# A change to a kernel

A Trainium2 kernel in Tile. Each change is traced through the code before it is run; then its result is given, and at the end why.

## The inputs

From the reference program:

~~~python
D_MODEL = 1024
BATCH = 1
SEQ = 512
DEPTH = 1
HEAD_DIM = 64
N_Q_HEADS = 8
N_KV_HEADS = 2
Q_PER_KV = N_Q_HEADS // N_KV_HEADS
ATTN_WIDTH = N_Q_HEADS * HEAD_DIM
KV_WIDTH = N_KV_HEADS * HEAD_DIM
WINDOW = 128
ATTN_BLOCK = WINDOW
ROPE_THETA = 10000.0
CONV_WIDTH = D_MODEL - ATTN_WIDTH
CONV_K = 3
IN_PROJ_WIDTH = ATTN_WIDTH + 2 * KV_WIDTH + 3 * CONV_WIDTH
SPLITS = (ATTN_WIDTH, ATTN_WIDTH + KV_WIDTH, ATTN_WIDTH + 2 * KV_WIDTH,
          ATTN_WIDTH + 2 * KV_WIDTH + CONV_WIDTH, ATTN_WIDTH + 2 * KV_WIDTH + 2 * CONV_WIDTH)
PEER_HEADS = 8
PEER_KEYS = 128
PEER_EXPERTS = PEER_KEYS * PEER_KEYS
PEER_TOPK = 16
PEER_QDIM = 256
PEER_HALF = PEER_QDIM // 2
PEER_CHUNK = 128
N_MOD = 6
EPS = 1e-6
NEG = -1e30
kernel_name = "hymba_swa_sink_shortconv_peer_adaln"
_drawn_inputs = setup_inputs
def setup_inputs(seed: int = 0) -> dict:
    key = jax.random.key(seed)
    ks = jax.random.split(key, 20)
    f32 = jnp.float32
    D = D_MODEL
    def nrm(k, shape, scale):
        return jax.random.normal(k, shape, f32) * scale
    return {
        "x": nrm(ks[0], (BATCH, SEQ, D), 1.0),
        "c": nrm(ks[1], (BATCH, D), 1.0),
        "positions": jnp.broadcast_to(jnp.arange(SEQ, dtype=jnp.int32)[None, :], (BATCH, SEQ)),
        "ada_w": nrm(ks[2], (DEPTH, D, N_MOD * D), 0.5 * D ** -0.5),
        "ada_b": nrm(ks[3], (DEPTH, N_MOD * D), 0.02),
        "norm1_g": 1.0 + nrm(ks[4], (DEPTH, D), 0.02),
        "w_in": nrm(ks[5], (DEPTH, D, IN_PROJ_WIDTH), D ** -0.5),
        "q_norm_g": 1.0 + nrm(ks[6], (DEPTH, HEAD_DIM), 0.02),
        "k_norm_g": 1.0 + nrm(ks[7], (DEPTH, HEAD_DIM), 0.02),
        "sinks": nrm(ks[8], (DEPTH, N_Q_HEADS), 0.5),
        "conv_w": nrm(ks[9], (DEPTH, CONV_K, CONV_WIDTH), CONV_K ** -0.5),
        "attn_out_g": 1.0 + nrm(ks[10], (DEPTH, ATTN_WIDTH), 0.02),
        "conv_out_g": 1.0 + nrm(ks[11], (DEPTH, CONV_WIDTH), 0.02),
        "w_out": nrm(ks[12], (DEPTH, D, D), D ** -0.5),
        "norm2_g": 1.0 + nrm(ks[13], (DEPTH, D), 0.02),
        "peer_wq": nrm(ks[14], (DEPTH, D, PEER_HEADS * PEER_QDIM), D ** -0.5),
        "peer_subkeys": nrm(ks[15], (DEPTH, PEER_HEADS, 2, PEER_KEYS, PEER_HALF), PEER_HALF ** -0.5),
        "peer_u": nrm(ks[16], (DEPTH, PEER_EXPERTS, D), D ** -0.5),
        "peer_v": nrm(ks[17], (DEPTH, PEER_EXPERTS, D), (PEER_HEADS * PEER_TOPK) ** -0.5),
    }
def setup_inputs(seed=0):
    import zlib
    import numpy as np
    out = dict(_drawn_inputs(seed))
    spreads = {}
    factors = {'norm1_g': 7.287,
     'q_norm_g': 8.0,
     'k_norm_g': 8.0,
     'sinks': 64.0,
     'attn_out_g': 8.0,
     'conv_out_g': 8.0,
     'norm2_g': 8.0,
     'peer_wq': 4.088,
     'peer_subkeys': 4.095,
     'peer_u': 4.596,
     'peer_v': 4.069}
    for name, (base, spread) in spreads.items():
        noise = np.random.default_rng([zlib.crc32(name.encode()), seed]).standard_normal(out[name].shape)
        drawn = base * np.exp(spread * noise) if base else spread * noise
        out[name] = __import__('jax').numpy.asarray(drawn.astype(out[name].dtype))
    for name, factor in factors.items():
        out[name] = (out[name] * factor).astype(out[name].dtype)
    return out
~~~

## The kernel

This version passes the check below. Parts that the changes do not touch are left out, as marked.

~~~python
import numpy as np
from contextlib import ExitStack
import concourse.bass as bass
import concourse.tile as tile
from concourse import mybir
F32 = mybir.dt.float32
F32R = mybir.dt.float32r
F16 = mybir.dt.float16
BF16 = mybir.dt.bfloat16
I32 = mybir.dt.int32
U32 = mybir.dt.uint32
AF = mybir.ActivationFunctionType
OP = mybir.AluOpType
X = mybir.AxisListType.X
PSUM = bass.MemoryType.PSUM
P = 128
T = 512
NCH = 4
D = 1024
DC = 8
ND = 3
TD = ND * P
HT = 32
TU = TD - HT
GT = T - TD
NEG = -1e30
EPS = 1e-6
NJ = 128
JG = 8
TB = 32
NB = TD // TB
GS = 32768.0
RING = 3
LOOK = 3
SPILL = 68
EARLY = 2
STB = 2
LD = 5
AHEAD = 7
LAST = 8
NR = 3
WHEN = (-1, 0, 2, 3)
PACE = (1.6, 4.4)
PLAN = ("q0 q1 k P2 M r0 V R P3 r1 q2 C00 r2 q3 T C01 M r3 M C02 A0 C10 M C11 A1 M C12 B0 C20 M M M A2 C21 B1 A3 "
        "C30 M C22 C31 C32 S B2 N B3 M M M")
SM = {}
_o = 0
for _n, _w in (("c", 8), ("ada_b", 48), ("n1g", 8), ("n2g", 8), ("qg", 1), ("kg", 1), ("ag", 4), ("cg", 4),
               ("cw", 12), ("sink", 8)):
    SM[_n] = (_o, _o + _w)
    _o += _w
NSM = _o
CS = {}
_o = 0
for _n, _w in (("ident", 128), ("iota", 128), ("invf", 1), ("blk", 128), ("perm", 128), ("mask", 256)):
    CS[_n] = (_o, _o + _w)
    _o += _w
NCS = _o
KEEP = 257
def constants():
    c = np.zeros((P, NCS), np.float32)
    r = np.arange(P)
    def put(name, a):
        c[:, CS[name][0]:CS[name][1]] = a
    put("ident", np.eye(P))
    put("blk", (r[:, None] // 64 == r[None, :] // 64))
    m = r[None, :]
    k = r[:, None]
    put("perm", np.where((m % 64 < 32) & (k == m + 32), -1.0, 0.0) + np.where((m % 64 >= 32) & (k == m - 32), 1.0, 0.0))
    kk = np.arange(256)[None, :]
    dist = r[:, None] + P - kk
    put("mask", np.where((dist >= 0) & (dist < P), 0.0, NEG))
    put("iota", np.broadcast_to(r[None, :], (P, P)))
    invf = (10000.0 ** -(np.arange(0, 64, 2) / 64.0)).astype(np.float32)
    put("invf", invf[r % 32][:, None])
    return c
def body(tc, p):
    nc = tc.nc
    es = ExitStack()
    def pool(name, bufs=1, **kw):
        st = ExitStack()
        return st.enter_context(tc.tile_pool(name=name, bufs=bufs, **kw)), st
    cp, cp_s = pool("cp")
    dp, dp_s = pool("dp", space=bass.MemoryType.DRAM)
    psm, psm_s = pool("psm", bufs=6, space=PSUM)
    psa, psa_s = pool("psa", bufs=2, space=PSUM)
    ld, ld_s = pool("ld")
    hl, hl_s = pool("hl")
    rt, rt_s = pool("rt", side="right")
    R2 = dict(tag="s2", bufs=3)
    tp, tp_s = pool("tp", side="right")
    T2 = dict(tag="t2", bufs=9)
    xp, xp_s = pool("xp", side="right")
    def bank(name):
        return psm.tile([P, 512], F32, tag="m", name=name)
    sm = cp.tile([P, NSM], F32, name="sm")
    nc.sync.dma_start(sm, p["small"])
    cst = cp.tile([P, KEEP], F32, name="cst")
    nc.sync.dma_start(cst, p["cst"][:, 0:KEEP])
    xT = xp.tile([P, DC, T], F32, name="xT")
    for k in range(0, DC, 2):
        nc.sync.dma_start(xT[:, k:k + 2, :], p["xT"][:, k:k + 2, :])
    def S(n, i=None, w=1):
        a, b = SM[n]
        return sm[:, a:b] if i is None else sm[:, a + i:a + i + w]
    def C(n):
        a, b = CS[n]
        return cst[:, a:b]
    ident = C("ident")
    ones = cp.tile([P, P], F32, name="ones")
    nc.vector.memset(ones, 1.0)
    eps = cp.tile([P, 1], F32, name="eps")
    nc.vector.memset(eps, EPS)
    eps64 = cp.tile([P, 1], F32, name="eps64")
    nc.vector.memset(eps64, 64 * EPS)
    iota1 = cp.tile([P, 32, 4], F16, name="iota1")
    nc.vector.tensor_copy(iota1.rearrange("p a b -> p (a b)"), C("iota"))
    iotaH = cp.tile([P, 8, 4], F16, name="iotaH")
    nc.vector.tensor_copy(iotaH, C("iota")[:, 0:P:16, None].to_broadcast([P, 8, 4]))
    iotaA = cp.tile([P, 16, 16], F16, name="iotaA")
    nc.vector.tensor_copy(iotaA, C("iota")[:, 0:16, None].to_broadcast([P, 16, 16]))
    mod = cp.tile([P, 48], F32, name="mod")
    s1 = cp.tile([P, 8], F32, name="s1")
    s2 = cp.tile([P, 8], F32, name="s2")
    csig = cp.tile([P, 8], F32, name="csig")
    ccol = cp.tile([P, 8], F32, name="ccol")
    nc.scalar.activation(csig, S("c"), AF.Exp, scale=-1.0)
    nc.vector.tensor_scalar_add(csig, csig, 1.0)
    nc.vector.reciprocal(csig, csig)
    nc.vector.tensor_mul(ccol, csig, S("c"))
    def rows_of(dst, cols):
        dg = ld.tile([P, 8, P], F32, tag="ld", bufs=LD, name="dg")
        nc.vector.tensor_mul(dg, ident[:, None, :].to_broadcast([P, 8, P]), cols[:, :, None].to_broadcast([P, 8, P]))
        for k in range(2):
            ps = psa.tile([P, 512], F32, tag="a", name="ro")
            nc.tensor.matmul(ps, ones, dg[:, 4 * k:4 * k + 4, :], start=True, stop=True)
            nc.scalar.activation(dst[:, k * 512:(k + 1) * 512], ps, AF.Copy)
    a1, a1_s = pool("a1")
    cact = a1.tile([P, D], F32, name="cact")
    rows_of(cact, ccol)
    cs2 = a1.tile([P, NCS - KEEP], F32, name="cs2")
    blk, perm, mask = (cs2[:, CS[n][0] - KEEP:CS[n][1] - KEEP] for n in ("blk", "perm", "mask"))
    mark = [None]
    def after(ins, mark):
        if mark is not None:
            tc.add_manual_dep(ins.ins, mark.ins.name, mybir.DependencyInfo(
                mybir.DependencyClass.Sync, mybir.DependencyReason.DATA), reason="pace")
    def split(h, l, f, by=nc.vector, when=None):
        nc.scalar.activation(h, f, AF.Copy)
        after(by.tensor_sub(l, f, h.bitcast(F32)), when)
    def load(src):
        raw = ld.tile([P, D], F32, tag="ld", bufs=LD, name="raw")
        nc.sync.dma_start(raw, src)
        return raw
    def parts(src, by=nc.vector, when=None):
        raw = load(src)
        h = hl.tile([P, D], F32R, tag="h", bufs=4, name="hi")
        l = hl.tile([P, D], F32R, tag="l", bufs=4, name="lo")
        split(h, l, raw, by, when)
        return h, l
    def weights_of(src, by=nc.vector, when=None):
        h, l = parts(src.rearrange("p a b -> p (a b)"), by, when)
        return (lambda k: h[:, k * P:(k + 1) * P]), (lambda k: l[:, k * P:(k + 1) * P])
    def mm3(ps, w, rh, rl, ks=range(DC), k0=0, k1=DC - 1):
        wh, wl = w
        for k in ks:
            nc.tensor.matmul(ps, wh(k), rh(k), start=(k == k0), stop=False)
            nc.tensor.matmul(ps, wh(k), rl(k), start=False, stop=False)
            mark[0] = nc.tensor.matmul(ps, wl(k), rh(k), start=False, stop=(k == k1))
    def ada(cols, mark=None):
        for b in cols:
            if mark is None:
                raw = load(p["ada"][b])
            else:
                raw = a1.tile([P, D], F32, tag="ada", bufs=2, name="ada")
                after(nc.sync.dma_start(raw, p["ada"][b]), mark)
            junk = rt.tile([P, D], BF16, name="junk", **R2)
            nc.vector.scalar_tensor_tensor(junk, raw, 1.0, cact, op0=OP.mult, op1=OP.mult,
                                           accum_out=mod[:, b:b + 1])
    def tmp(name):
        return tp.tile([P, T], F32, name=name, **T2)
    def squared(b, so_far=None):
        q = tmp("sq")
        nc.scalar.activation(q, b, AF.Square)
        if so_far is not None:
            nc.vector.tensor_add(q, q, so_far)
        return q
    def modulated(h, l, x, r, s, b):
        f = tmp("f")
        nc.vector.scalar_tensor_tensor(f, x, s, r, op0=OP.mult, op1=OP.mult)
        nc.scalar.activation(h, f, AF.Identity, bias=b)
        nc.vector.scalar_tensor_tensor(l, f, b, h.bitcast(F32), op0=OP.add, op1=OP.subtract)
        return f
    def square(ps, b, i, n, w=None):
        q = tmp("sq")
        nc.scalar.activation(q, b, AF.Square)
        nc.tensor.matmul(ps, ones if w is None else w, q, start=(i == 0), stop=(i == n - 1))
    def grouped(ps, q, first, last):
        for c in range(NCH):
            end = nc.tensor.matmul(ps[32 * c:32 * c + 32, 0:P], ones[:, 0:32], q[:, c * P:(c + 1) * P], start=first,
                                   stop=last)
        return end
    def grouped_root(ps, n):
        r = cp.tile([P, P], F32, tag="r", name="r", bufs=1)
        nc.scalar.activation(r, ps[:, 0:P], AF.Sqrt, scale=1.0 / n, bias=eps)
        nc.vector.reciprocal(r, r)
        return r
    spread_end = [None]
    def spread(r):
        ps = psa.tile([P, 512], F32, tag="a", name="rr")
        for c in range(NCH):
            spread_end[0] = nc.tensor.matmul(ps[:, c * P:(c + 1) * P], ident[:, 32 * c:32 * c + 1].to_broadcast([P, P]),
                                             r, start=True, stop=True)
        return ps
    def rstd(ps, n):
        r = tmp("rstd")
        nc.scalar.activation(r, ps, AF.Sqrt, scale=1.0 / n, bias=eps)
        nc.vector.reciprocal(r, r)
        return r
    modv = mod.rearrange("p (a k) -> p a k", a=6)
    adabv = S("ada_b").rearrange("p (a k) -> p a k", a=6)
    ps = bank("ss1")
    sq = None
    for k in range(DC):
        sq = squared(xT[:, k, :], sq)
    nc.tensor.matmul(ps, ones, sq, start=True, stop=True)
    r1 = rstd(ps, D)
    hH = a1.tile([P, DC, T], F32R, tag="hH", name="hH")
    hL = a1.tile([P, DC, T], F32R, tag="hL", name="hL")
    hh, hlo = (lambda k: hH[:, k, :]), (lambda k: hL[:, k, :])
    FIRST = (4, 5, 0, 1)
    pj, wj = {}, {}
    psr = [None]
    def ada_rows(r):
        if r % 2 == 0:
            psr[0] = psa.tile([P, 2, 2, P], F32, tag="a", name="psr")
        ps = psr[0][:, r % 2]
        for n in range(2):
            w = load(p["adaR"][r, n].rearrange("p a b -> p (a b)"))
            for i in range(4):
                kb = 4 * n + i
                nc.tensor.matmul(ps, ccol[:, kb:kb + 1].to_broadcast([P, P]), w[:, i * 256:(i + 1) * 256],
                                 start=(kb == 0), stop=(kb == DC - 1))
        return ps
    ORDER = (*range(DC - NR, DC), *range(DC - NR))
    def some_weights(m):
        for b, w in zip(FIRST, WHEN):
            if w == m:
                wj[b] = weights_of(p["w_in"][b])
    some_weights(-1)
    for m, k in enumerate(ORDER):
        if k < DC - NR:
            ada((k, 8 + k))
        else:
            ps = ada_rows(m)
            for q in range(2):
                pick = rt.tile([P, P], F32, tag="pick", name="pick", bufs=1)
                nc.vector.scalar_tensor_tensor(pick, ps[:, q, :], 1.0, ident, op0=OP.mult, op1=OP.mult,
                                               accum_out=modv[:, q, k:k + 1])
        nc.vector.tensor_add(modv[:, 0:2, k], modv[:, 0:2, k], adabv[:, 0:2, k])
        nc.vector.scalar_tensor_tensor(s1[:, k:k + 1], mod[:, 8 + k:9 + k], 1.0, S("n1g", k), op0=OP.add, op1=OP.mult)
        f = tmp("f")
        nc.vector.tensor_mul(f, xT[:, k, :], r1)
        nc.scalar.activation(f, f, AF.Identity, scale=s1[:, k:k + 1], bias=mod[:, k:k + 1])
        split(hH[:, k, :], hL[:, k, :], f)
        some_weights(m)
        if m == 4:
            nc.sync.dma_start(cs2, p["cst"][:, KEEP:])
    for b in FIRST:
        pj[b] = bank("pj")
    for k in ORDER:
        for b in FIRST:
            mm3(pj[b], wj[b], hh, hlo, [k], ORDER[0], ORDER[-1])
    pos = tmp("pos").bitcast(I32)
    nc.sync.dma_start(pos, p["pos"].partition_broadcast(P))
    cosT = a1.tile([P, T], F32, name="cosT")
    sinT = a1.tile([P, T], F32, name="sinT")
    ang = tmp("f")
    nc.vector.tensor_scalar_mul(ang, pos, C("invf"))
    nr = tmp("f2")
    MAGIC = 12582912.0
    nc.vector.tensor_scalar(nr, ang, float(1.0 / (2 * np.pi)), MAGIC, op0=OP.mult, op1=OP.add)
    nc.vector.tensor_scalar_sub(nr, nr, MAGIC)
    c1 = 6.28125
    c2 = float(np.float32(np.float16(2 * np.pi - c1)))
    c3 = float(np.float32(2 * np.pi - c1 - c2))
    for cc in (c1, c2, c3):
        nc.vector.scalar_tensor_tensor(ang, nr, -cc, ang, op0=OP.mult, op1=OP.add)
    nc.vector.tensor_scalar(ang, ang, 3.1415925, -3.1415925, op0=OP.min, op1=OP.max)
    nc.scalar.activation(sinT, ang, AF.Sin)
    nc.vector.scalar_tensor_tensor(nr, ang, -1.0, ang, op0=OP.mult, op1=OP.max)
    nc.vector.tensor_scalar(nr, nr, -1.0, float(np.pi / 2), op0=OP.mult, op1=OP.add)
    nc.scalar.activation(cosT, nr, AF.Sin)
    qT = a1.tile([P, 4, T], F32, name="qT")
    kT = a1.tile([P, T], F32, name="kT")
    vN = a1.tile([P, NCH, P], F32, name="vN")
    convT = a1.tile([P, 4, T], F32, name="convT")
    attnT = a1.tile([P, 4, T], F32, name="attnT")
    def proj(b):
        w = weights_of(p["w_in"][b])
        ps = bank("pj")
        mm3(ps, w, hh, hlo)
        return ps
    def qk0(ps):
        ss = bank("ss")
        square(ss, ps, 0, 1, blk)
        return ss
    ssq = psa.tile([P, NCH, 8], F32, tag="a", name="ssq")
    rq = a1.tile([P, NCH, 8], F32, name="rq")
    def q0(ps, b):
        qn = tmp("qn")
        nc.scalar.activation(qn, ps, AF.Identity, scale=S("qg"))
        q = tmp("sq")
        nc.scalar.activation(q, ps, AF.Square)
        for c in range(NCH):
            nc.tensor.matmul(ssq[:, c, b:b + 5:4], q[:, c * P:(c + 1) * P], blk[:, 0:65:64], start=True, stop=True)
        return qn
    def qk1(ps, ss, g):
        r = rstd(ss, 64)
        qn = tmp("qn")
        nc.vector.scalar_tensor_tensor(qn, ps, g, r, op0=OP.mult, op1=OP.mult)
        return qn
    def qk2(qn, dst):
        pr = bank("rot")
        nc.tensor.matmul(pr, perm, qn, start=True, stop=True)
        t2 = tmp("t2")
        nc.vector.tensor_mul(t2, pr, sinT)
        nc.vector.tensor_mul(qn, qn, cosT)
        nc.vector.tensor_add(dst, qn, t2)
    def attend1(n):
        k0 = 0 if n else P
        s = a1.tile([P, 8, 256], F32, tag="s", name="s", bufs=2)
        for b2 in range(2):
            pss = [bank("sc") for g in range(2)]
            for i in range(2):
                b = 2 * b2 + i
                for g, ps in enumerate(pss):
                    gp = slice(64 * g, 64 * g + 64)
                    nc.tensor.matmul(ps[:, i * 256 + k0:(i + 1) * 256], qT[gp, b, n * P:(n + 1) * P],
                                     kT[gp, (n - 1) * P + k0:(n + 1) * P], start=True, stop=True)
            for g, ps in enumerate(pss):
                for i in range(2):
                    h = 4 * g + 2 * b2 + i
                    nc.vector.scalar_tensor_tensor(s[:, h, k0:], ps[:, i * 256 + k0:(i + 1) * 256], rq[:, n, h:h + 1],
                                                   mask[:, k0:], op0=OP.mult, op1=OP.add)
        m = a1.tile([P, 8], F32, name="m", bufs=2)
        nc.vector.reduce_max(m, s[:, :, k0:], axis=X)
        nc.vector.tensor_max(m, m, S("sink"))
        nm = a1.tile([P, 8], F32, name="nm", bufs=2)
        nc.vector.tensor_scalar_mul(nm, m, -1.0)
        den = a1.tile([P, 8], F32, name="den", bufs=2)
        for h in range(8):
            nc.scalar.activation(s[:, h, k0:], s[:, h, k0:], AF.Exp, bias=nm[:, h:h + 1],
                                 accum_out=den[:, h:h + 1])
        es_ = a1.tile([P, 8], F32, name="es_", bufs=2)
        nc.vector.tensor_add(es_, S("sink"), nm)
        nc.scalar.activation(es_, es_, AF.Exp)
        nc.vector.tensor_add(den, den, es_)
        nc.vector.reciprocal(den, den)
        for h in range(8):
            nc.vector.tensor_scalar_mul(s[:, h, k0:], s[:, h, k0:], den[:, h:h + 1])
        return s
    def attend2(n, s):
        k0 = 0 if n else P
        po = bank("po")
        ptr, pT = {}, {}
        def turned(h):
            ptr = bank("pT")
            for kb in range(k0 // P, 2):
                nc.tensor.transpose(ptr[:, kb * P:(kb + 1) * P], s[:, h, kb * P:(kb + 1) * P], ident)
            pT[h] = a1.tile([P, 256], F32, tag="pT", name="pT", bufs=4)
            nc.scalar.activation(pT[h][:, k0:], ptr[:, k0:256], AF.Copy)
        def products(b):
            for kb in range(k0 // P, 2):
                for g in range(2):
                    gp = slice(64 * g, 64 * g + 64)
                    nc.tensor.matmul(po[gp, b * P:(b + 1) * P], vN[:, n - 1 + kb, gp],
                                     pT[b + 4 * g][:, kb * P:(kb + 1) * P], start=(kb == k0 // P), stop=(kb == 1))
        for b in range(4):
            turned(b)
            turned(b + 4)
            if b > 0:
                products(b - 1)
        products(3)
        nc.scalar.activation(attnT[:, :, n * P:(n + 1) * P], po.rearrange("p (a b) -> p a b", a=4), AF.Copy)
    cv = {}
    def conv(m, part):
        ps = proj(6 + 3 * m + part)
        if part == 0:
            cv[m] = tmp("cc")
            nc.scalar.activation(cv[m], ps, AF.Copy)
        elif part == 1:
            hb = a1.tile([P, T + 2], F32, tag="hb", name="hb", bufs=1)
            nc.vector.memset(hb[:, 0:2], 0.0)
            nc.vector.tensor_mul(hb[:, 2:], ps, cv[m])
            y = cv[m] = tmp("y")
            nc.vector.tensor_scalar_mul(y, hb[:, 0:T], S("cw", m))
            for k in (1, 2):
                nc.vector.scalar_tensor_tensor(y, hb[:, k:k + T], S("cw", 4 * k + m), y, op0=OP.mult, op1=OP.add)
        else:
            nc.vector.tensor_mul(convT[:, m, :], ps, cv.pop(m))
    rest = list(range(16, 48))
    def more_ada(n=2):
        ada(rest[:n], mark[0])
        del rest[:n]
    vT = tmp("vT")
    nc.scalar.activation(vT, pj[5], AF.Copy)
    kg = S("kg")
    def part_norm(ss, src, g, o):
        r = rstd(ss, 512)
        for k in range(4):
            f = tmp("f")
            nc.vector.scalar_tensor_tensor(f, src[:, k, :], S(g, k), r, op0=OP.mult, op1=OP.mult)
            split(mH[:, o + k, :], mL[:, o + k, :], f)
    py, wo = {}, {}
    mh, ml = (lambda k: mH[:, k, :]), (lambda k: mL[:, k, :])
    def out_half(b, half):
        if half == 0:
            wo[b] = weights_of(p["w_out"][b])
            py[b] = bank("py")
        mm3(py[b], wo[b], mh, ml, range(4 * half, 4 * half + 4))
    HEAD = 4
    sa, nq = {}, {}
    for step in PLAN.split():
        n = [int(x) for x in step[1:]]
        match step[0]:
            case "k":
                nk = qk1(pj[4], qk0(pj[4]), kg)
            case "q":
                nq[n[0]] = q0(pj[n[0]], n[0])
            case "P":
                pj[n[0]] = proj(n[0])
            case "V":
                pt = bank("vt")
                for c in range(NCH):
                    nc.tensor.transpose(pt[:, c * P:(c + 1) * P], vT[:, c * P:(c + 1) * P], ident)
                nc.scalar.activation(vN.rearrange("p a b -> p (a b)"), pt, AF.Copy)
            case "r":
                qk2(nq.pop(n[0]), qT[:, n[0], :])
            case "R":
                qk2(nk, kT)
            case "T":
                nc.scalar.activation(rq, ssq, AF.Sqrt, bias=eps64)
                nc.vector.reciprocal(rq, rq)
            case "A":
                sa[n[0]] = attend1(n[0])
            case "B":
                attend2(n[0], sa[n[0]])
            case "C":
                conv(*n)
            case "M":
                more_ada()
            case "S":
                ssc = bank("ssc")
                for k in range(4):
                    square(ssc, convT[:, k, :], k, 4)
            case "N":
                mH = a1.tile([P, DC, T], F32R, tag="hH", name="mH")
                mL = a1.tile([P, DC, T], F32R, tag="hL", name="mL")
                part_norm(ssc, convT, "cg", 0)
    ssa = bank("ssa")
    for k in range(4):
        square(ssa, attnT[:, k, :], k, 4)
    for b in range(HEAD):
        out_half(b, 0)
    part_norm(ssa, attnT, "ag", 4)
    ab = S("ada_b")
    nc.vector.tensor_add(mod[:, 16:24], mod[:, 16:24], ab[:, 16:24])
    x1s = dp.tile([NCH, P, D], F32, name="x1s")
    def turned(half, when, cs):
        out = []
        for c in cs:
            ps = bank("xt")
            for i in range(4):
                after(nc.tensor.transpose(ps[:, i * P:(i + 1) * P], xT[:, 4 * half + i, c * P:(c + 1) * P], ident),
                      when)
            out.append((half, c, ps))
        return out
    def stored(blocks, when, own=False):
        for half, c, ps in blocks:
            xn = rt.tile([P, 512], F32, name="xn", **R2) if own else tmp("xn")
            after(nc.scalar.activation(xn, ps, AF.Copy), when)
            nc.scalar.dma_start(x1s[c][:, half * 512:(half + 1) * 512], xn)
    nc.vector.tensor_add(mod[:, 24:40], mod[:, 24:40], ab[:, 24:40])
    nc.vector.scalar_tensor_tensor(s2, mod[:, 32:40], 1.0, S("n2g"), op0=OP.add, op1=OP.mult)
    ss2 = bank("ss2")
    sq = None
    for b in range(DC):
        if b >= HEAD:
            out_half(b, 0)
        out_half(b, 1)
        x = nc.vector.scalar_tensor_tensor(xT[:, b, :], py.pop(b), mod[:, 16 + b:17 + b], xT[:, b, :],
                                           op0=OP.mult, op1=OP.add)
        if b == DC - 2:
            x6 = x
        if 0 < b < DC - 1:
            sq = squared(xT[:, b - 1, :], sq)
        if b < 6:
            more_ada(3)
    some = turned(0, mark[0], range(2))
    sq = squared(xT[:, 6, :], sq)
    grouped(ss2, sq, True, False)
    end = grouped(ss2, squared(xT[:, 7, :]), False, True)
    some += turned(0, end, range(2, NCH))
    nc.vector.tensor_add(mod[:, 40:48], mod[:, 40:48], ab[:, 40:48])
    a1_s.close()
    pp, pp_s = pool("pp")
    h2H = pp.tile([P, DC, TU], F32R, name="h2H")
    h2L = pp.tile([P, DC, TU], F32R, name="h2L")
    slots = pp.tile([P, 5, TD], F16, name="slots")
    iT, jhT, jlT, g1T, g2T = (slots[:, k] for k in range(5))
    h2N = pp.tile([P, D], F32, name="h2N")
    hN = pp.tile([P, D], F32, name="hN")
    eH = pp.tile([P, HT], I32, name="eH")
    aH = pp.tile([P, HT], F32, name="aH")
    wN = pp.tile([P, P], F32, name="wN")
    sH = pp.tile([P, 16], F32, name="sH")[:, 0:1]
    nc.vector.memset(wN, 0.0)
    nc.vector.memset(sH, 1.0)
    up, up_s = pool("up")
    hx, hx_s = pool("hx")
    fH = hx.tile([P, DC, T], F32R, name="fH")
    fL = hx.tile([P, DC, T], F32R, name="fL")
    r2 = spread(grouped_root(ss2, D))
    stored(some, end)
    some = turned(1, spread_end[0], range(2))
    early = [(weights_of(p["wq"][b], when=x6 if b else None), bank("pq")) for b in range(EARLY)]
    for k in range(DC):
        modulated(fH[:, k, :], fL[:, k, :], xT[:, k, :], r2, s2[:, k:k + 1], mod[:, 24 + k:25 + k])
        for w, o in early:
            mm3(o, w, lambda k: fH[:, k, :], lambda k: fL[:, k, :], [k])
        if k == 0:
            first_piece = mark[0]
    begun = mark[0]
    stored(some, first_piece, True)
    stored(turned(1, first_piece, range(2, NCH)), first_piece, True)
    xp_s.close()
    tp_s.close()
    r4, r4_s = pool("r4", side="right")
    R4 = dict(tag="s4", bufs=6)
    rp, rp_s = pool("rp", side="right")
    Ad = dp.tile([SPILL // 2, P, 2, TU], F32, name="Ad")
    ring = {}
    lead = [0]
    ends = []
    free = [True]
    def first(by=nc.vector):
        j = lead[0]
        if j == NJ:
            return
        lead[0] += 1
        w = weights_of(p["uL"][j], by)
        ps = bank("pa")[:, 0:TU] if free[0] else psa.tile([P, TU], F32, tag="a", name="pa")
        mm3(ps, w, lambda k: h2H[:, k, :], lambda k: h2L[:, k, :])
        ends.append(mark[0])
        m, i = divmod(j, 2)
        if i == 0:
            ring[m] = up.tile([P, 2, TU], F32, name="sp", bufs=3) if j < SPILL else \
                rg.tile([P, 2, TU], F32, name="ge", bufs=RING)
        nc.scalar.activation(ring[m][:, i], ps, AF.Gelu_apprx_tanh)
        if i and j < SPILL:
            nc.sync.dma_start(Ad[m], ring.pop(m))
    def level1(sc, v, ids, mark=None):
        after(nc.vector.max(v[:, 0:8], sc), mark)
        nc.vector.max_index(ids[:, 0:8], v[:, 0:8], sc)
        rest = rt.tile([P, P], F32, tag="rest", name="rest", bufs=2)
        nc.vector.match_replace(rest, v[:, 0:8], sc, -3e38)
        nc.vector.max(v[:, 8:16], rest)
        nc.vector.max_index(ids[:, 8:16], v[:, 8:16], rest)
    def level2(h, n, R):
        cand = R["pool"].tile([P, n, 112], F32, tag=f"cand{n}", name="cand", bufs=1)
        V = R["V"][:, :, h]
        nc.vector.tensor_add(cand[:, :, 0:64].rearrange("p c (a b) -> p c a b", a=4),
                             V[:, :, 0, 0:4, None].to_broadcast([P, n, 4, 16]),
                             V[:, :, 1, None, :].to_broadcast([P, n, 4, 16]))
        nc.vector.tensor_add(cand[:, :, 64:112].rearrange("p c (a b) -> p c a b", a=12),
                             V[:, :, 0, 4:16, None].to_broadcast([P, n, 12, 4]),
                             V[:, :, 1, None, 0:4].to_broadcast([P, n, 12, 4]))
        pos = R["pos"]
        for c in range(n):
# ... lines 581 to 586 left out
    def lookup(n, R, hs=slice(0, 8)):
        pl, pos = R["pool"], R["pos"][:, :, hs]
        nh = hs.stop - hs.start
        def it(name, dt, tag):
            return pl.tile([P, n, nh, 16], dt, tag=f"{tag}{n}", name=name, bufs=1)
        def wide(name):
            return rt.tile([P, nh, 16, 16], F16, name=name, **R2) if n == 1 else \
                lk.tile([P, nh, 16, 16], F16, name=name, bufs=2 * ND if name == "ex" else 1)
        def expanded(c, q):
            x = wide("ex")
            nc.scalar.activation(x, R["I"][:, c, hs, q, :, None].to_broadcast([P, nh, 16, 16]), AF.Copy)
            return x
# ... lines 599 to 601 left out
        a, b = it("ra", F16, "ra"), it("rb", F16, "rb")
        nc.vector.scalar_tensor_tensor(a, p2, -12.0, p4, op0=OP.add, op1=OP.max)
        l12, b1 = it("l12", U32, "da"), it("rb1", F32, "db")
        nc.vector.tensor_single_scalar(l12, pos, 12, op=OP.bitwise_and)
        nc.vector.scalar_tensor_tensor(b1, pos, 64.0, l12, op0=OP.is_lt, op1=OP.mult)
        l2 = it("l2", U32, "da")
        nc.vector.tensor_single_scalar(l2, pos, 3, op=OP.bitwise_and)
# ... lines 609 to 623 left out
    def weights(n, R, mark=None):
        g = R["g"]
        v = R["v"]
        sh = [P, n, 8, 16]
        nc.vector.tensor_sub(g, v, v[:, :, :, 0:1].to_broadcast(sh))
        after(nc.scalar.activation(g, g, AF.Exp), mark)
        z = rt.tile([P, n, 8], F32, tag=f"z{n}", name="z", bufs=1)
        nc.vector.reduce_sum(z, g, axis=X)
        nc.vector.reciprocal(z, z)
        nc.vector.tensor_mul(g, g, z[:, :, :, None].to_broadcast(sh))
    def results(n, pl):
        R = {x: pl.tile([P, n, 8, 16], F32, tag=f"R{x}{n}", name=f"R{x}{n}") for x in "vijg"}
        R["V"] = pl.tile([P, n, 8, 2, 16], F32, tag=f"V{n}", name=f"V{n}")
        R["I"] = pl.tile([P, n, 8, 2, 16], U32, tag=f"I{n}", name=f"I{n}")
        R["pos"] = pl.tile([P, n, 8, 16], U32, tag=f"pos{n}", name=f"pos{n}")
        R["pool"] = pl
        return R
    Rd = results(ND, rp)
    scg = [r4.tile([P, 8, P], F32, name=f"scg{k}", **R4) for k in range(2)]
    def tmp(name):
        return rp.tile([P, T], F32, tag="t2", name=name, bufs=4)
    f2 = hx.tile([P, DC, 2 * P], F32, name="f2")
    def rows_turned(r):
        pg = [bank("pg0"), bank("pg1")]
        for k in range(DC):
            nc.tensor.transpose(pg[k // 4][:, (k % 4) * P:(k % 4 + 1) * P], f2[:, k, r * P:(r + 1) * P], ident)
        for k in range(2):
            nc.scalar.activation((hN, h2N)[r][:, k * 512:(k + 1) * 512], pg[k], AF.Copy)
    def query(hp):
        sk = rp.tile([P, P], F32, tag="sk", name="sk", bufs=3)
        if hp < EARLY:
            ps = early[hp][1]
        else:
            w = weights_of(p["wq"][hp], nc.gpsimd, {2: end, 3: begun}.get(hp))
            ps = bank("pq")
            mm3(ps, w, lambda k: fH[:, k, :], lambda k: fL[:, k, :])
        nc.sync.dma_start(sk, p["sk"][hp])
        qs = tmp("qs")
        nc.scalar.activation(qs, ps, AF.Copy)
        return qs, sk
    def scores(hp, qs, sk):
        h, q = divmod(hp, 2)
        pc = bank("psc")
        for c in range(NCH):
            nc.tensor.matmul(pc[:, c * P:(c + 1) * P], qs[:, c * P:(c + 1) * P], sk, start=True, stop=True)
        sc = tmp("scd")[:, 0:TD].rearrange("p (c k) -> p c k", c=ND)
        nc.scalar.activation(sc, pc[:, 0:TD].rearrange("p (c k) -> p c k", c=ND), AF.Copy)
        nc.scalar.activation(scg[hp // 8][:, hp % 8, :], pc[:, TD:T], AF.Copy)
        for c in range(ND):
            level1(sc[:, c, :], Rd["V"][:, c, h, q], Rd["I"][:, c, h, q])
        if q:
            level2(h, ND, Rd)
    last = None
    for hp in range(16):
        so_far = mark[0]
        now = query(hp)
        if last:
# ... lines 681 to 684 left out
            if hp in (5, 7, 9, 11):
                k = slice(hp - 5, hp - 3)
                sq = [P, 2, P // HT, HT]
                after(nc.gpsimd.tensor_add(f2[:, k, 0:P].rearrange("p k (q t) -> p k q t", t=HT),
                                           fH[:, k, None, TU:TD].bitcast(F32).to_broadcast(sq),
                                           fL[:, k, None, TU:TD].bitcast(F32).to_broadcast(sq)), so_far)
                after(nc.gpsimd.tensor_add(f2[:, k, P:], fH[:, k, TD:].bitcast(F32), fL[:, k, TD:].bitcast(F32)),
                      so_far)
# ... lines 693 to 701 left out
    done = []
    more = [False, []]
    def numbers(dst, R, c, ks=slice(0, P)):
        e = rt.tile([P, P], F32, tag="ef", name="ef", bufs=1)
        nc.vector.scalar_tensor_tensor(e[:, ks], R["j"][:, c].rearrange("p a b -> p (a b)")[:, ks], 128.0,
                                       R["i"][:, c].rearrange("p a b -> p (a b)")[:, ks], op0=OP.mult, op1=OP.add)
        nc.vector.tensor_copy(dst[:, ks], e[:, ks])
    def fetch(tab, e):
        more[0] = bool(more[1]) and not more[0]
        t = more[1][0].tile([P, D], F32, name="row2", bufs=4) if more[0] else r4.tile([P, D], F32, name="row", **R4)
        d = nc.gpsimd.indirect_dma_start(out=t, out_offset=None, in_=tab,
                                         in_offset=bass.IndirectOffsetOnAxis(ap=e, axis=0))
        if len(done) > 1:
            after(d, done.pop(0))
        return t
    def dot(a, t, h):
        junk = rt.tile([P, D], BF16, name="junk", **R2)
        return nc.vector.scalar_tensor_tensor(junk, t, 1.0, h, op0=OP.mult, op1=OP.mult, accum_out=a)
    held = [None, True]
    def last_dense():
        rows = []
# ... lines 723 to 734 left out
        m = rt.tile([P, 1], F32, tag="mH", name="mH", bufs=1)
        nc.vector.tensor_reduce(sH[P - HT:P], wN[P - HT:P, :], axis=X, op=OP.max, apply_absolute_value=True)
        nc.vector.tensor_scalar_max(sH[P - HT:P], sH[P - HT:P], 1e-30)
        nc.vector.reciprocal(m[P - HT:P], sH[P - HT:P])
# ... lines 739 to 741 left out
        gate_parts(slice(TU, TD), pt[:, P - HT:P])
    def gate_parts(cs, src):
        nc.scalar.activation(g1T[:, cs], src, AF.Copy, scale=GS)
        nc.vector.scalar_tensor_tensor(g2T[:, cs], src, GS, g1T[:, cs], op0=OP.mult, op1=OP.subtract)
    gN = pp.tile([P, P], F32, name="gN")
    def to_slots(c):
# ... lines 748 to 752 left out
        jI = rp.tile([P, P], I32, tag="jI", name="jI", bufs=ND)
        nc.scalar.activation(jI, pt[:, P:2 * P], AF.Copy)
        jl = rp.tile([P, P], I32, tag="jl", name="jl", bufs=ND)
# ... lines 756 to 761 left out
    for n, _ in enumerate(lookup(ND, Rd)):
        if n == 1:
            ei = rt.tile([P, P], I32, tag="rest", name="ei", bufs=2)
# ... lines 765 to 770 left out
        for k in range(LOOK):
# ... lines 772 to 778 left out
            if n == 2 * ND - 1 and k == 0:
                to_slots(0)
                held[1] = False
    for k in range(3):
        first()
# ... lines 784 to 786 left out
    def route(Rg, ei, heads):
        for h in heads:
            for q in range(2):
                level1(scg[h // 4][:, (2 * h + q) % 8, :], Rg["V"][:, 0, h, q], Rg["I"][:, 0, h, q], ends[-3])
                yield 1.4
            level2(h, 1, Rg)
            yield 1.9
        for _ in lookup(1, Rg, slice(heads.start, heads.stop)):
            yield 2.5
        numbers(ei, Rg, 0, slice(16 * heads.start, 16 * heads.stop))
    def gathered():
        Rg = results(1, rg)
        ei = rg.tile([P, P], I32, name="eG")
        av = rg.tile([P, P], F32, name="av")
# ... lines 801 to 804 left out
        def row(k, known=2 * P):
            while len(rows) < min(k + 1 + AHEAD, known):
                q, i = divmod(len(rows), P)
                rows.append(fetch(vR if q else p["uR"], ei[:, i:i + 1]))
            t, rows[k] = rows[k], None
            return t
        routed = False
        while len(rows) < AHEAD:
            rows.append(fetch(p["uR"], ei[:, len(rows):len(rows) + 1]))
        first_row = ends[-12]
        yield 2.5
        for k in range(P):
# ... lines 817 to 820 left out
            if not routed:
# ... lines 822 to 824 left out
                if k == P // 2 - 1:
                    for x in others:
                        yield x
                    routed = True
        weights(1, Rg, mark[0])
        nc.scalar.activation(av, av, AF.Gelu_apprx_tanh)
        nc.vector.tensor_mul(av, av, Rg["g"].rearrange("p c a b -> p (c a b)"))
        ga = r4.tile([P, D], F32, name="ga", **R4)
        for k in range(P):
# ... lines 834 to 836 left out
            else:
                nc.vector.scalar_tensor_tensor(ga, t, av[:, k:k + 1], ga, op0=OP.mult, op1=OP.add)
            yield 1.3
        total[0] = ga
    acc = {}
    Gd = dp.tile([NB, P, NJ, TB], F32, name="Gd")
    stage, low = [None], [None]
    def build(bt):
        if bt % 2 == 0:
            t2 = slice(bt * 16, (bt + 2) * 16)
            x = gb.tile([P, 5, 32, 4], F16, name="x", bufs=1)
            nc.scalar.activation(x, slots[:, :, t2, None].to_broadcast([P, 5, 32, 4]), AF.Copy)
            H = gb.tile([P, 32, 8, 4], F16, name="H", bufs=1)
            L, L1 = [gb.tile([P, 32, 4, 4], F16, name=n, bufs=1) for n in ("L", "L1")]
# ... lines 851 to 861 left out
        A, B1, B2 = [gb.tile([P, 16, P], F16, name=n, bufs=2) for n in ("A", "B1", "B2")]
# ... lines 863 to 865 left out
        sh = [P, 16, 8, 4, 4]
        for B, L in ((B1, L1), (B2, L2)):
            nc.vector.tensor_mul(B.rearrange("p t (h a b) -> p t h a b", h=8, a=4),
                                 H[:, ts, :, None, :].to_broadcast(sh), L[:, ts, None].to_broadcast(sh))
        if bt % 2 == 0:
            stage[0] = gb.tile([P, NJ, TB], F32, tag="st", name="st", bufs=STB)
        for b in range(4):
            ps = bank("gps")
            for t in range(4):
                o = ps[:, t * P:(t + 1) * P]
                nc.tensor.matmul(o, A[:, 4 * b + t], B1[:, 4 * b + t], start=True, stop=False)
                nc.tensor.matmul(o, A[:, 4 * b + t], B2[:, 4 * b + t], start=False, stop=True)
            t0 = (bt % 2) * 16 + b * 4
            nc.scalar.activation(stage[0][:, :, t0:t0 + 4], ps.rearrange("p (t j) -> p j t", t=4), AF.Copy,
# ... lines 880 to 882 left out
    def gated(m):
        if 2 * m < SPILL:
            a = up.tile([P, 2, TU], F32, name="sp", bufs=3)
# ... lines 886 to 889 left out
        if j == 0:
            G[0] = dn.tile([P, NB, JG, TB], F32, tag="G", name="G", bufs=2)
            nc.sync.dma_start(G[0], Gd[:, :, 2 * m:2 * m + JG, :].rearrange("b p j t -> p b j t"))
        g = G[0][:, :, j:j + 2, :].rearrange("p b j t -> p j b t")
        w = dn.tile([P, 2, TD], F32, tag="w", name="w", bufs=2)
# ... lines 895 to 899 left out
        wh = dn.tile([P, 2, TD], F32R, tag="wwh", name="wwh", bufs=2)
        wl = dn.tile([P, 2, TD], F32R, tag="wwl", name="wwl", bufs=2)
        split(wh, wl, w)
        return [(wh[:, i], wl[:, i]) for i in range(2)]
    def second(js, ws):
        ops = [(*w, *parts(p["vL"][j])) for j, w in zip(js, ws)]
        for c, hf in [(c, hf) for hf in range(2) for c in range(ND)] if len(js) == 1 else \
# ... lines 907 to 909 left out
            for j, (wh, wl, vh, vl) in zip(js, ops):
                if j == 0:
                    acc[c, hf] = bank(f"o{c}{hf}")
                o = acc[c, hf]
                nc.tensor.matmul(o, wh[:, cs], vh[:, hs], start=(j == 0), stop=False)
                nc.tensor.matmul(o, wh[:, cs], vl[:, hs], start=False, stop=False)
                last = nc.tensor.matmul(o, wl[:, cs], vh[:, hs], start=False, stop=(j == NJ - 1))
        mark[0] = last
        done.append(last)
        del done[:-2]
    def load_x1(c):
        x1 = r4.tile([P, D], F32, name="x1", **R4)
        nc.sync.dma_start(x1, x1s[c])
        return x1
    def finish(c, halves, x1):
        for k, o in enumerate(halves):
            hs = slice(k * 512, (k + 1) * 512)
            f = rt.tile([P, 512], F32, name="fo", **R2)
            if c == ND - 1:
                nc.vector.scalar_tensor_tensor(f, o, sH, gate2[:, hs], op0=OP.mult, op1=OP.mult)
            else:
                nc.vector.tensor_mul(f, o, gate2[:, hs])
            nc.vector.tensor_add(x1[:, hs], f, x1[:, hs])
            nc.sync.dma_start(p["out"][c * P:(c + 1) * P, hs], x1[:, hs])
    gb, gb_s = pool("gb")
    free[0] = False
    total = [None]
    gth = gathered()
# ... lines 938 to 961 left out
    G = [None]
    for j in range(0, NJ, 2):
# ... lines 964 to 974 left out
        if j == NJ - 4:
            for _ in gth:
                pass
            gate2 = r4.tile([P, D], F32, name="gate2", **R4)
            rows_of(gate2, mod[:, 40:48])
            finish(ND, [total[0][:, 0:512], total[0][:, 512:1024]], load_x1(ND))
            x1 = [load_x1(c) for c in range(ND)]
# ... lines 982 to 985 left out
def layout(i):
    f = {k: np.asarray(v) for k, v in i.items()}
    def rows(w):
        k, n = w.shape
        return np.ascontiguousarray(w.reshape(k // P, P, n // P, P).transpose(2, 1, 0, 3))
    def cols(v):
        return v.reshape(-1, P).T
    heads = np.concatenate([np.r_[64 * b:64 * b + 64, 64 * (b + 4):64 * (b + 4) + 64] for b in range(4)])
    A, KV = 512, 128
# ... lines 995 to 1001 left out
    sm = np.concatenate([
        cols(f["c"][0]), cols(f["ada_b"][0]), cols(f["norm1_g"][0]), cols(f["norm2_g"][0]),
        np.tile(f["q_norm_g"][0], 2)[:, None], np.tile(f["k_norm_g"][0], 2)[:, None],
        cols(f["attn_out_g"][0][heads]), cols(f["conv_out_g"][0]),
        cols(f["conv_w"][0].reshape(-1)), np.tile(f["sinks"], (P, 1)),
# ... lines 1007 to 1025 left out
def kernel(**inputs):
    import concourse.bacc as bacc
    from concourse.bass_utils import run_bass_kernel_spmd
    arrays = layout(inputs)
    nc = bacc.Bacc("TRN2", target_bir_lowering=False, num_devices=1)
    p = {k: nc.dram_tensor(f"in_{k}", a.shape, mybir.dt.from_np(a.dtype), kind="ExternalInput").ap()
         for k, a in arrays.items()}
    p["out"] = nc.dram_tensor("out_0", (T, D), F32, kind="ExternalOutput").ap()
    with tile.TileContext(nc) as tc:
        body(tc, p)
    r = run_bass_kernel_spmd(nc, [{f"in_{k}": a for k, a in arrays.items()}], core_ids=[0])
    return r.results[0]["out_0"].reshape(1, T, D)
~~~

## The check

Each version is built for the chip and then run in the instruction-level simulator with its race detector on. The run must end, and the outputs must be finite and agree with the reference within bounds. A version can fail by a data race, a semaphore race, a deadlock, NaN or inf, wrong values, a read of memory that it has not written, or a refusal by the build. The simulator fills memory that was never written with NaN and refuses most reads of bytes that still belong to an earlier tile. Tile gives a tile its slot at its first write; tiles of one tag take their slots in the order in which the code first writes them, while other ready work may be reordered; a deadlock over slots is found when the kernel is built. The race detector takes semaphore waits and drains, with what follows from them, as order. Queue order serves between TensorE's matmuls and transposes, except in the row-tile case below; on another engine it does not order a compute instruction's write after an earlier compute instruction's read, whatever the distance. It also counts as data races, when nothing orders them, two engines on one PSUM bank and 32-partition quadrant, reads included; two matmuls from different row tiles of one tiling mode into one bank and quadrant; and two Pool instructions in which different Q7 cores both read or both write the same 16 partitions, the cores being counted from each operand's start partition. A wait on an engine's compute instruction covers its earlier compute instructions. Most reads of SBUF or PSUM bytes last written under another tensor's name are refused, padding included.

## Change 1, to the kernel above

~~~diff
--- before.py
+++ after.py
@@ -41,8 +41,8 @@
 NR = 3
 WHEN = (-1, 0, 2, 3)
 PACE = (1.6, 4.4)
-PLAN = ("q0 q1 k P2 M r0 V R P3 r1 q2 C00 r2 q3 T C01 M r3 M C02 A0 C10 M C11 A1 M C12 B0 C20 M M M A2 C21 B1 A3 "
-        "C30 M C22 C31 C32 S B2 N B3 M M M")
+PLAN = ("q0 q1 k P2 M r0 V R P3 M r1 q2 C00 M r2 q3 T C01 M r3 M C02 A0 C10 M C11 A1 M C12 B0 C20 M M M A2 C21 B1 A3 "
+        "C30 M C22 C31 C32 S B2 N B3")
 SM = {}
 _o = 0
 for _n, _w in (("c", 8), ("ada_b", 48), ("n1g", 8), ("n2g", 8), ("qg", 1), ("kg", 1), ("ag", 4), ("cg", 4),
@@ -201,7 +201,7 @@
                                    stop=last)
         return end
     def grouped_root(ps, n):
-        r = cp.tile([P, P], F32, tag="r", name="r", bufs=1)
+        r = cp.tile([P, P], F32, tag="r", name="r", bufs=2)
         nc.scalar.activation(r, ps[:, 0:P], AF.Sqrt, scale=1.0 / n, bias=eps)
         nc.vector.reciprocal(r, r)
         return r
@@ -399,6 +399,8 @@
                 nc.vector.scalar_tensor_tensor(y, hb[:, k:k + T], S("cw", 4 * k + m), y, op0=OP.mult, op1=OP.add)
         else:
             nc.vector.tensor_mul(convT[:, m, :], ps, cv.pop(m))
+            if m < 3:
+                cv["sq"] = squared(convT[:, m, :], cv.get("sq"))
     rest = list(range(16, 48))
     def more_ada(n=2):
         ada(rest[:n], mark[0])
@@ -406,8 +408,7 @@
     vT = tmp("vT")
     nc.scalar.activation(vT, pj[5], AF.Copy)
     kg = S("kg")
-    def part_norm(ss, src, g, o):
-        r = rstd(ss, 512)
+    def part_norm(r, src, g, o):
         for k in range(4):
             f = tmp("f")
             nc.vector.scalar_tensor_tensor(f, src[:, k, :], S(g, k), r, op0=OP.mult, op1=OP.mult)
@@ -452,18 +453,26 @@
                 more_ada()
             case "S":
                 ssc = bank("ssc")
-                for k in range(4):
-                    square(ssc, convT[:, k, :], k, 4)
+                grouped(ssc, cv["sq"], True, False)
+                grouped(ssc, squared(convT[:, 3, :]), False, True)
+                rc = grouped_root(ssc, 512)
             case "N":
                 mH = a1.tile([P, DC, T], F32R, tag="hH", name="mH")
                 mL = a1.tile([P, DC, T], F32R, tag="hL", name="mL")
-                part_norm(ssc, convT, "cg", 0)
+                part_norm(spread(rc), convT, "cg", 0)
+    out_half(0, 0)
+    sq = None
+    for k in range(4):
+        sq = squared(attnT[:, k, :], sq)
+    out_half(1, 0)
     ssa = bank("ssa")
-    for k in range(4):
-        square(ssa, attnT[:, k, :], k, 4)
-    for b in range(HEAD):
+    grouped(ssa, sq, True, True)
+    ra = grouped_root(ssa, 512)
+    out_half(2, 0)
+    ra = spread(ra)
+    for b in range(3, HEAD):
         out_half(b, 0)
-    part_norm(ssa, attnT, "ag", 4)
+    part_norm(ra, attnT, "ag", 4)
     ab = S("ada_b")
     nc.vector.tensor_add(mod[:, 16:24], mod[:, 16:24], ab[:, 16:24])
     x1s = dp.tile([NCH, P, D], F32, name="x1s")
@@ -481,8 +490,6 @@
             xn = rt.tile([P, 512], F32, name="xn", **R2) if own else tmp("xn")
             after(nc.scalar.activation(xn, ps, AF.Copy), when)
             nc.scalar.dma_start(x1s[c][:, half * 512:(half + 1) * 512], xn)
-    nc.vector.tensor_add(mod[:, 24:40], mod[:, 24:40], ab[:, 24:40])
-    nc.vector.scalar_tensor_tensor(s2, mod[:, 32:40], 1.0, S("n2g"), op0=OP.add, op1=OP.mult)
     ss2 = bank("ss2")
     sq = None
     for b in range(DC):
@@ -497,6 +504,9 @@
             sq = squared(xT[:, b - 1, :], sq)
         if b < 6:
             more_ada(3)
+        if b == 3:
+            nc.vector.tensor_add(mod[:, 24:40], mod[:, 24:40], ab[:, 24:40])
+            nc.vector.scalar_tensor_tensor(s2, mod[:, 32:40], 1.0, S("n2g"), op0=OP.add, op1=OP.mult)
     some = turned(0, mark[0], range(2))
     sq = squared(xT[:, 6, :], sq)
     grouped(ss2, sq, True, False)
~~~

### Trace

1. The diff, hunk by hunk.
- `PLAN`: an `M` is added after `P3` and one after `C00`, and the closing `M M M` goes. This touches `rest`, `mod` columns and the `ada` tag.
- `grouped_root`: tag "r" in `cp` goes from 1 to 2 buffers, 512 bytes more.
- `conv`, part 2: for m < 3 a running sum of squares is kept in `cv["sq"]`, in tag "t2".
- `part_norm` takes `r` instead of calling `rstd`.
- Steps `S` and `N`, and the block after the plan: `grouped`, `grouped_root` and `spread` replace two loops of four `square` calls each, and `out_half(0..3, 0)` are interleaved. This touches tag "m", tag "a" and tag "r".
- The bias add on `mod[:, 24:40]` and the write of `s2` move into the loop at b == 3.

2. Are the `mod` columns still all written before use? Counting `M` in the new plan: after P2, P3, C00, C01, r3, C10, A1, three after C20, one after C30. That is 11, two columns each, so 22 columns: 16 to 37. The old plan had 12, reaching 39. Ten remain: 38 to 47.
In the loop `more_ada(3)` takes 38-40 at b=0, 41-43 at b=1, 44-46 at b=2 and 47 at b=3. At b=4 and 5 the list is empty.

3. Who reads columns 38 and 39? The add on `mod[:, 24:40]` would have read them unwritten at its old place. Now `if b == 3:` follows `more_ada(3)`, and 38 and 39 were traced at b=0. `s2` is formed from 32:40 just after.
The add on `mod[:, 16:24]` before the loop needs 16-23, done by the fourth `M`. The add on `mod[:, 40:48]` stays after the loop. `s2` and `mod[:, 24 + k]` are first read in `modulated`, later in the code. Each bias add occurs once.

4. Can the two earlier `M` steps stall? `after(nc.sync.dma_start(raw, p["ada"][b]), mark)` waits for the last matmul of P3, or of C00. Those matmuls' weights were loaded by DMAs earlier in the code on the same queue, and their splits precede too. So every wait points backwards, and the two "ada" slots are freed by the DVE reduction of earlier columns. No cycle.

5. The running sum. At C02, m=0: `squared(convT[:, 0, :], None)` writes q with ACT. At C12 it writes a new q, then `nc.vector.tensor_add(q, q, so_far)` with both inputs in SBUF at partition 0. C22 repeats that for m=2. C32 has m=3 and skips it. `S` comes after C32 and adds `squared(convT[:, 3, :])` as a second group part. All four chunks are counted once.
The key "sq" does not meet the integer keys that `cv.pop(m)` removes.

6. Does holding that tile starve tag "t2", nine slots? At C02 `vT` (until V), `nk` (until R) and all four `nq` (until r3) are spent. Live are the conv tile, the sum and a scratch. Between C12 and C22 come C20 cc, C21 y, C30 cc and the new q: four or five live. Then in `S` one square, in `N` four `f`, then the attention squares, two live at a time. Nine slots hold these in code order, and no early tile waits for a later one.

7. Is `grouped` right for this data? Each c writes `ps[32 * c:32 * c + 32, 0:P]` with `ones[:, 0:32]`, K=128, M=32. So quadrant c gets, on 32 equal rows, the sums of 128 tokens. With `first` True, `last` False, then False, True, the second pass adds. The Trainium skill's PSUM page states that `first_mm` clears the bank only over the quadrants written, so quadrant c=1's start leaves c=0's bits alone. The four are column tiles with a common full row range, so no two row tiles meet in a quadrant. For `ssa` one pass with True, True covers a sum already taken over k=0..3.

8. `grouped_root` reads `ps[:, 0:P]`: 128 partitions by 128 columns, all written in step 7. The scale is 1/512 and the bias `eps` is `[P, 1]`, as `rstd(ss, 512)` had. Then `spread` multiplies by the broadcast column `ident[:, 32c]`, giving out[m, t] = r[32c, t] in columns of chunk c: the full 512 columns, finite inputs. The division into token chunks matches `q[:, c * P:(c + 1) * P]`.

9. Is the new operand of `part_norm` legal? `scalar_tensor_tensor(f, src[:, k, :], S(g, k), r, ...)` now has `r` in PSUM, `src` in SBUF and a pointer scalar in SBUF. The PSUM page allows VectorE one tensor input from PSUM; here there is exactly one, fp32. The output is in SBUF.

10. Tag "a", two banks. `ssq` is held from q0 until `T`, whose ACT read ends it. `spread(rc)` in `N` comes well after, and no other user of the tag lies between. `spread(ra)` takes the other bank; `spread(grouped_root(ss2, D))` needs a release of `rc`'s, which the conv `part_norm` gives without depending on anything later. Tag "r": `rc`, `ra`, and the third for `ss2`, whose slot was freed by `spread(rc)`.
`spread_end[0]` is now set by three `spread` calls, but `some = turned(1, spread_end[0], ...)` follows the third with no other `spread` between, so it sees the right matmul.

11. Tag "m", six banks. `ssc` is written in `S` before B2's banks and freed by the `Sqrt` read in `S`. Afterwards py0, py1, `ssa`, py2, py3 make five; the old order also had five. `ss2` is first written after the loop. At b=4 `py[4]` comes after `x` for b=0 could free py0. Does PE order block? `ssa`'s matmuls wait on B3 and the squares, and py1's on mH 0..3, neither on later PE work.

12. Weights: `out_half(0, 0)` to `out_half(3, 0)` hold four `h` and four `l` slots as before; `range(3, HEAD)` is just b=3. The fifth pair waits for `out_half(0, 1)`, which stands before `out_half(4, 0)` in the code. `mm3` on half 0 reads `mH[0..3]`, written by the conv `part_norm`; half 1 reads 4..7, from `part_norm(ra, attnT, "ag", 4)`, placed before the loop. The start flag falls at k=0 and the stop at k=7.

13. A bank conflict? `ssc`, `ssa` and both spread banks each have PE writing, then one engine reading, with the read depending on the writes. The slot's next user waits for that read. The earlier 64-row score matmuls in a reused bank lie behind a DVE read and a release, so they cannot meet `grouped`.

14. Space. With 32-byte padding, `cp` is 4224 now. While a1 is open: a1 102816, hl 32768, ld 20480, tp 18432, xp 16384 and `cp` total 195104, plus `rt`. The visible `rt` tiles give 8352, or 14496 if `wide` has eight heads: 209600 at most, against about 212992. So 512 bytes more fit there. The later phases include pools some of whose tiles sit in left-out lines (`lookup`), so their totals cannot be formed; growth is 512 bytes.

15. Precision: squares are summed in fp32 on DVE instead of in PSUM. `ss2` and the first norm already use that form; the change is rounding only.

16. Weighing: no fault follows from the printed lines. The riskiest new access is the bias add of columns 38 and 39, closed by `if b == 3:` standing after the `more_ada(3)` of b=0. The remaining doubts are the unseen space totals and rounding near a top-k tie. The forecast is that the version passes.

Verdict before the run: it passes the check (chance of passing: 88 in 100).

### Result

The version passed the check.

## Why change 1 passed

A near version read memory that it had not written, or went out of bounds:

~~~text
RuntimeError: Attempt to read data for sbuf tensor mod_102 (id: 15) accessed memory that's partially uninitialized
~~~

From that version to this one:

~~~diff
--- before.py
+++ after.py
@@ -491,6 +491,4 @@
             after(nc.scalar.activation(xn, ps, AF.Copy), when)
             nc.scalar.dma_start(x1s[c][:, half * 512:(half + 1) * 512], xn)
-    nc.vector.tensor_add(mod[:, 24:40], mod[:, 24:40], ab[:, 24:40])
-    nc.vector.scalar_tensor_tensor(s2, mod[:, 32:40], 1.0, S("n2g"), op0=OP.add, op1=OP.mult)
     ss2 = bank("ss2")
     sq = None
@@ -507,4 +505,7 @@
         if b < 6:
             more_ada(3)
+        if b == 3:
+            nc.vector.tensor_add(mod[:, 24:40], mod[:, 24:40], ab[:, 24:40])
+            nc.vector.scalar_tensor_tensor(s2, mod[:, 32:40], 1.0, S("n2g"), op0=OP.add, op1=OP.mult)
     some = turned(0, mark[0], range(2))
     sq = squared(xT[:, 6, :], sq)
~~~

The place most likely to break is the first read of `mod` columns 38 and 39. `more_ada` takes columns from `rest`, which starts at 16, two per `M`. The old `PLAN` has twelve `M`, so columns 16 to 39 were traced before the loop; that protected the add on `mod[:, 24:40]` where it used to stand. The new `PLAN` has eleven, which reach only 37.

In this version the loop's `more_ada(3)` traces 38 to 40 at b == 0, and the add stands under `if b == 3:`, after them. `s2` is formed from `mod[:, 32:40]` on the next line, and `modulated` reads both later.

The near version keeps the add and the `s2` line before the loop. There the add takes in two columns that no instruction has yet written. The message names `mod_102` as "partially uninitialized", and these two lines are the only ones that differ, so they are the cause.

The rule comes from the code and the message: a dependency orders a read after writes already traced, and a write traced later cannot supply it. Without that placement the add would use stale bytes on a chip too (not run).

The trace in hindsight. The forecast was right. Steps 2 and 3 decided it: eleven `M`, columns 16 to 37, then 38 to 40 at b=0, with the add at b == 3. Step 3 also said the old place "would have read them unwritten", which the near version's message confirms. Recounted: `cp` 4224, a1 102816 and the 209600 total agree. Step 14 left the later phases open because some of their tiles sit in left-out lines; the pass settles that the build finds room, and that the rounding named in step 15 stays within the check's bounds.

To carry over. When a change removes or moves calls that fill a tile's columns from a running list, recount which columns are written before each slice read of that tile, and check that the read stands after the last of them in the code.
